# A change to a kernel

A Trainium2 kernel in raw Bass. Each change is traced through the code before it is run; then its result is given, and at the end why.

## The inputs

From the reference program:

~~~python
D_MODEL = 1024
BATCH = 1
SEQ = 256
DEPTH = 2
CHUNK = 64
N_A_LAYERS = DEPTH // 2
N_B_LAYERS = DEPTH - N_A_LAYERS
GMLP_BLOCK = 128
GMLP_WIDTH = D_MODEL
GMLP_GROUPS = 8
GMLP_GROUP_DIM = GMLP_WIDTH // GMLP_GROUPS
N_HEADS = 16
HEAD_DIM = D_MODEL // N_HEADS
LEFT_CHUNKS = 8
BAND = (LEFT_CHUNKS + 1) * CHUNK
PAD = LEFT_CHUNKS * CHUNK
REL_CLIP = 128
REL_SIZE = 2 * REL_CLIP + 1
D_FF = ((8 * D_MODEL // 3 + 127) // 128) * 128
CONV_WIDTH = 3
EPS = 1e-6
NEG_INF = -1e30
PLE_DIM = 256
SB_HEADS = 8
SB_HEAD_DIM = 64
SB_WIDTH = SB_HEADS * SB_HEAD_DIM
RW_HEADS = 8
RW_HEAD_DIM = 64
RW_WIDTH = RW_HEADS * RW_HEAD_DIM
RW_DECAY_LORA = 64
RW_AAA_LORA = 64
RW_GATE_LORA = 160
RW_GN_EPS = 64e-5
RW_IN = 3 * RW_WIDTH + RW_DECAY_LORA + RW_AAA_LORA + RW_GATE_LORA
HYB_IN = 3 * SB_WIDTH + RW_IN
HYB_OUT = SB_WIDTH + RW_WIDTH
MLA_HEADS = 16
MLA_NOPE = 64
MLA_ROPE = 32
MLA_V = 64
MLA_Q_RANK = 384
MLA_KV_RANK = 256
MLA_DOWN = MLA_Q_RANK + MLA_KV_RANK + MLA_ROPE
def setup_inputs(seed=0):
    out = dict(first_inputs(seed))
    for name, value in second_inputs(seed + 1).items():
        if name != "x":
            out[name + "_2"] = value
    return out
def setup_inputs(seed=0):
    import zlib
    import numpy as np
    out = dict(_drawn_inputs(seed))
    spreads = {}
    factors = {'a_v_norm_g': 5.007,
     'a_b_s': 7.592,
     'kv_norm_g': 8.0,
     'b_norm_g': 8.0,
     'f_conv_b': 5.26,
     'ffn_conv_b_2': 8.0,
     'ple_gate_norm_2': 5.866,
     'rw_a0_2': 4.227,
     'rw_k_k_2': 2.999,
     'rw_ln_w_2': 3.168,
     'rw_ln_b_2': 8.0,
     'mla_q_norm_2': 8.0,
     'mla_kv_norm_2': 5.198}
    for name, (base, spread) in spreads.items():
        noise = np.random.default_rng([zlib.crc32(name.encode()), seed]).standard_normal(out[name].shape)
        drawn = base * np.exp(spread * noise) if base else spread * noise
        out[name] = __import__('jax').numpy.asarray(drawn.astype(out[name].dtype))
    for name, factor in factors.items():
        out[name] = (out[name] * factor).astype(out[name].dtype)
    return out
~~~

## The kernel

This version passes the check below. Parts that the changes do not touch are left out, as marked.

~~~python
from contextlib import ExitStack
import numpy as np
import concourse.bass as bass
from concourse import mybir
F32 = mybir.dt.float32
F32R = mybir.dt.float32r
I32 = mybir.dt.int32
ALU = mybir.AluOpType
ACT = mybir.ActivationFunctionType
AX_X = mybir.AxisListType.X
P = 128
T = 256
D = 1024
KD = D // P
FF = 2816
KF = FF // P
# ... lines 17 to 28 left out
MLA_SCALE = 96 ** -0.5
DECAY = -float(np.exp(np.float64(-0.5)))
_PLAN = [("gm_u", 2), ("gm_v", 4), ("gm_w", 2), ("gm_o", 4), ("up0", 22), ("dn0", 11),
         ("at_k", 4), ("at_q", 4), ("at_v", 4), ("at_o", 4), ("up1", 22), ("dn1", 11),
         ("hy", 14), ("hy_o", 4), ("up2", 22), ("dn2", 11), ("pl_p0", 1), ("pl_g0", 4),
         ("ml_d", 3), ("ml_k", 2), ("ml_v", 1), ("ml_q", 3), ("ml_o", 4),
         ("up3", 22), ("dn3", 11), ("pl_p1", 1), ("pl_g1", 4)]
C0, NCH = {}, 0
for _name, _n in _PLAN:
    C0[_name] = NCH
    NCH += _n
_VECS = [("a_norm", 8), ("a_vnorm", 8), ("kv_norm", 8), ("b_norm", 8), ("f_norm0", 8), ("f_norm1", 8),
         ("cw0", 132), ("cw1", 132), ("cb0", 44), ("cb1", 44), ("fin1", 8),
         ("at_norm0", 8), ("at_norm1", 8), ("ff_norm0", 8), ("ff_norm1", 8),
# ... lines 43 to 46 left out
         ("eps", 1), ("gn_eps", 1), ("freq", 1), ("turn", 1), ("phase", 1), ("ln256", 1)]
VC, NV = {}, 0
for _name, _n in _VECS:
# ... lines 50 to 65 stand in the diff
BESIDE = 8
def source(c):
    if c < 2:
# ... lines 69 to 75 left out
    if c in (C0["hy"] + 9, C0["hy"] + 10):
        return 2 * C0["hy"] + 19 - c
# ... lines 78 to 84 left out
LOOPED = ((2, C0["at_q"] // RING), ((C0["at_o"] + RING - 1) // RING, (C0["hy"] + 9) // RING),
          ((C0["hy"] + 10) // RING + 1, C0["ml_d"] // RING),
# ... lines 87 to 91 left out
def build(nc, stream, x_t, vecs, wst, bsp, rel, hyc, w0, lora, mlc, pos, p_t, out):
    with ExitStack() as ctx:
        def sem(name):
            return ctx.enter_context(nc.semaphore(name))
        def sb(name, shape, dt=F32, where=ctx):
            return where.enter_context(nc.sbuf_tensor(name, shape, dt))
        raw = [sb(f"raw{i}", [P, CHUNK]) for i in range(RING)]
        w_hi = [sb(f"w_hi{i}", [P, CHUNK], F32R) for i in range(RING)]
        w_lo = [sb(f"w_lo{i}", [P, CHUNK], F32R) for i in range(RING)]
        hT = sb("hT", [P, KD, T])
# ... lines 102 to 107 stand in the diff
        xB = sb("xB", [P, KD, 2, T], F32R)
        with ExitStack() as ph:
            xt = sb("xt", [P, KD, T], where=ph)
# ... lines 111 to 117 left out
            with ExitStack() as f:
                uT = sb("uT", [P, KD, T], where=f)
                vnat = sb("vnat", [P, 2, D], where=f)
# ... lines 121 to 126 left out
            with ExitStack() as f:
                at_qT = sb("at_qT", [P, KD, T], where=f)
                at_k = sb("at_k", [P, KD, T], where=f)
                at_v = sb("at_v", [P, 2, D], where=f)
# ... lines 131 to 134 left out
            with ExitStack() as f:
# ... lines 136 to 138 left out
                ml_v = sb("ml_v", [P, 2, D], where=f)
# ... lines 140 to 148 left out
            xt_flat = xt[:].rearrange("p k t -> p (k t)")
# ... lines 150 to 159 left out
            with ExitStack() as f:
                hcon = sb("hcon", [P, HCON], where=f)
                w0_wlal = sb("w0_wlal", [P, 768], where=f)
# ... lines 163 to 168 stand in the diff
            slot += [sb(f"slot{i}", [P, RBLK, T], where=f) for i in range(12, 16)]
        w0b, wlal = w0_wlal[:, 0:512], w0_wlal[:, 512:768]
# ... lines 171 to 177 left out
        ps = ctx.enter_context(nc.psum_tensor("ps", [P, 8, 512], F32))
        eye, ones = eye_ones[:, 0:P], eye_ones[:, P:2 * P]
        def half(bank, h):
            return ps[:, bank, T * h:T * h + T]
        def col(name, j=0, n=1):
            return vec[:, VC[name] + j:VC[name] + j + n]
        def dcol(name, j, off):
            if isinstance(j, int):
                return col(name, off + j)
# ... lines 187 to 202 left out
        h_updated = sem("h_updated")
        sq_made = sem("sq_made")
        ss_summed = sem("ss_summed")
# ... lines 206 to 211 stand in the diff
        raw_hi = sem("raw_hi")
        raw_lo = sem("raw_lo")
        raw_scaled = sem("raw_scaled")
        dve_own = sem("dve_own")
        act_own = sem("act_own")
# ... lines 217 to 258 left out
        def wait_mat(eng, i, n, but=None):
            for order, s in ((BY_ACT, mat_act), (BY_DVE, mat_dve)):
                if i in order and s is not but:
                    eng.wait_ge(s, sum(EVACS.get(j, 1) * 2 for j in order[:order.index(i)]) + n)
# ... lines 263 to 266 left out
            return slot[(1, 0, 2)[i]][:, b, :]
        def hy_bank(g):
# ... lines 269 to 274 stand in the diff
            return slot[i][:].rearrange("p b t -> p (b t)")
        class Own:
            def __init__(self, eng, s):
                self.eng, self.s, self.n = eng, s, 0
            def mark(self, ins):
                ins.then_inc(self.s, 1)
                self.n += 1
                return self.n
            def wait(self, n=None):
                self.eng.wait_ge(self.s, self.n if n is None else n)
        class Chunk:
            def __init__(self, first, it=None):
                self.first, self.it, self.slot = first, it, first % RING
            def count(self, more):
                return self.first + more if self.it is None else self.it * RING + (self.first + more)
            def landed(self):
                n = 16 * (self.first // RING + 1)
                return n if self.it is None else self.it * 16 + n
            def ahead(self):
                if self.it is None and self.first + AHEAD >= NCH:
                    return None
                return Chunk(self.first + AHEAD, self.it)
# ... lines 297 to 301 left out
        def wait_up(eng, g):
            if g in ends_chunk:
                eng.wait_ge(chunk_used, ends_chunk[g] + 1)
            else:
                eng.wait_ge(up_done, g + 1 - sum(e < g for e in ends_chunk))
        @block.sync
        def _(sp):
# ... lines 309 to 312 left out
            for b in range(2):
                sp.dma_start(hT[:, 2 * b:2 * b + 2], x_t[:, 2 * b:2 * b + 2]).then_inc(x_landed[b], 16)
            sp.dma_start(*half_chunk(0, 1)).then_inc(raw_landed[0], 16)
            for b in range(2, 4):
                sp.dma_start(hT[:, 2 * b:2 * b + 2], x_t[:, 2 * b:2 * b + 2]).then_inc(x_landed[b], 16)
# ... lines 318 to 336 left out
            for b in range(4):
                sp.wait_ge(xt_made, FINAL_XT + 2 * b + 2)
                sp.dma_start(out[:, 2 * b:2 * b + 2], xt[:, 2 * b:2 * b + 2]).then_inc(stored, 16)
            sp.wait_ge(stored, 64)
        @block.gpsimd
        def _(pool):
            def add_squares(n):
                pool.wait_ge(sq_made, 4 * n + 2)
                nc.gpsimd.tensor_tensor(xt[:, 0:2, :], xt[:, 0:2, :], xt[:, 2:4, :], ALU.add).then_inc(sq_added, 1)
                if n in FOLDED:
                    pool.wait_ge(sq_made, 4 * n + 3)
                    pool.wait_ge(sq_added, ADDED_BY[n] + 1)
                    nc.gpsimd.tensor_tensor(xt[:, 0:2, :], xt[:, 0:2, :], xt[:, 4:6, :], ALU.add).then_inc(sq_added, 1)
            nc.gpsimd.memset(wsT[:, 0, :], 0.0).then_inc(cleared, 1)
            add_squares(N_GM)
            pool.wait_ge(sq_added, ADDED_BY[N_GM] + 2)
            pool.wait_ge(gm_landed, 32)
            nc.gpsimd.memset(wsT[64:128, :, 0:64], 0.0).then_inc(gm_masked, 1)
            add_squares(N_FF0)
            add_squares(N_AT)
            pool.wait_ge(h_updated, 8)
            pool.dma_start(at_bias[:], rel).then_inc(bias_landed, 16)
            pool.wait_ge(sq_added, ADDED_BY[N_AT] + 2)
# ... lines 360 to 366 stand in the diff
            add_squares(N_HY)
# ... lines 368 to 374 stand in the diff
            pool.dma_start(ml_pos[:], bass.AP(pos.tensor, 0, [[0, P], [1, T]])).then_inc(ml_landed, 16)
# ... lines 376 to 382 stand in the diff
        @block.scalar
        def _(act):
            own = Own(act, act_own)
# ... lines 386 to 391 left out
            def inverse_root(dst, sums, width, made):
                own.mark(nc.scalar.activation(dst, sums, ACT.Ln, bias=col("eps"), scale=1.0 / width))
                own.wait()
                nc.scalar.activation(dst, dst, ACT.Exp, scale=-0.5).then_inc(made, 1)
# ... lines 396 to 402 stand in the diff
                    nc.scalar.preload_act_table_set("natural_log_exp_and_others")
                act.wait_ge(h_updated, 4 * (n - 1) + b + 1)
                if n in EARLY:
                    round_early(n, b)
                nc.scalar.activation(xt[:, 2 * b:2 * b + 2, :], hT[:, 2 * b:2 * b + 2, :],
                                     ACT.Square).then_inc(sq_made, 1)
            def square_norm(n):
                for b in range(4):
                    square(n, b)
                root_norm(n)
            def root_norm(n):
                act.wait_ge(ss_summed, n + 1)
                inverse_root(rs[:], half(4, 0), D, rs_made)
            def round_unit(o, dst, u):
                lo, hi = UNITS[u]
                act.wait_ge(xt_made, 8 * o + hi)
                nc.scalar.activation(dst[:, lo:hi, 0, :], xt[:, lo:hi, :], ACT.Copy).then_inc(x_hi_made, 1)
# ... lines 420 to 422 left out
            def split_and_square(name, n):
# ... lines 424 to 429 left out
                root_norm(n)
            def ffn(f, n):
                c0, base, both = C0[f"up{f}"], PAIRS * f, f < 2
                goff = KF if both else 0
                def linear(acc, bank, q, off):
                    for b in range(2):
                        j = 2 * q + b if isinstance(q, int) else q * 2 + b
                        last = nc.scalar.activation(acc[:, b, :], half(bank, b), ACT.Identity,
                                                    bias=dcol(f"cb{f}", j, off),
                                                    scale=dcol(f"cw{f}", j, off + 2 * (goff + KF)))
# ... lines 440 to 521 left out
            def square_x(b):
                nc.scalar.activation(xt[:, 2 * b:2 * b + 2, :], hT[:, 2 * b:2 * b + 2, :], ACT.Square).then_inc(sq_made, 1)
# ... lines 524 to 533 left out
            own.wait()
# ... lines 535 to 538 left out
            own.wait()
# ... lines 540 to 558 left out
            nc.scalar.activation(vnat[:, 1, :], vnat[:, 1, :], ACT.Copy, scale=gm_rs[:, 1:2]).then_inc(gm_scaled, 1)
# ... lines 560 to 578 left out
            def qkv_copy(g):
                act.wait_ge(chunk_used, C0["at_k"] + g + 1)
                two = ps[:, g if g < 4 else g % 2, :].rearrange("p (b t) -> p b t", b=2)
                if g < 4:
                    ins = nc.scalar.activation(at_k[:, 2 * g:2 * g + 2, :], two, ACT.Copy)
                elif g < 8:
                    ins = nc.scalar.activation(at_qT[:, 2 * (g - 4):2 * (g - 4) + 2, :], two, ACT.Copy, scale=0.125)
                else:
                    ins = nc.scalar.activation(at_v[:, :, T * (g - 8):T * (g - 7)], two, ACT.Copy)
                ins.then_inc(qkv_evac, 1)
            for g in range(5):
                if g >= early:
                    split_hi(Chunk(C0["at_k"] + g).ahead())
                else:
                    act.wait_ge(raw_scaled, SCALED_AT[N_AT] + g + 1)
# ... lines 594 to 633 left out
            round_o(0, 6)
            round_o(0, 7)
# ... lines 636 to 647 stand in the diff
                if u >= 2:
                    act.wait_ge(after_made, u - 1)
                buf, z = sb_l[u % 2][:], ps[:, 4 + 2 * (u % 2):6 + 2 * (u % 2), 0:384]
                own.mark(nc.scalar.activation(buf, z, ACT.Abs))
                own.wait()
                own.mark(nc.scalar.activation(buf, buf, ACT.Exp, scale=-1.0))
                own.wait()
# ... lines 655 to 661 left out
            def decay(dst, i, sign):
                cums = ps[:, 2:6, :].rearrange("p b (t i n) -> p b t i n", t=2, i=2)
                nc.scalar.activation(slot[dst][:].rearrange("p b (t n) -> p b t n", t=2), cums[:, :, :, i, :], ACT.Exp,
                                     scale=sign).then_inc(decay_made, 1)
            def hy_copy(g):
                act.wait_ge(chunk_used, c0 + g + 1)
                if g < EARLY[N_HY][1]:
                    act.wait_ge(raw_scaled, SCALED_AT[N_HY] + g + 1)
                two = ps[:, hy_bank(g), :].rearrange("p (b t) -> p b t", b=2)
                if g < 8:
                    for b in range(2 if g < 7 else 1):
                        last = nc.scalar.activation(mixed_block(2 * g + b), half(hy_bank(g), b), ACT.Copy,
                                                    scale=om_mu[:, 2 * g + b:2 * g + b + 1])
                    last.then_inc(hy_lin, 1)
                elif g in (8, 10):
                    nc.scalar.activation(sb_q[:, g - 8:g - 6, :], two, ACT.Copy, scale=0.125).then_inc(hy_evac, 1)
# ... lines 678 to 696 left out
            nc.scalar.activation(slot[9][:], slot[8][:], ACT.Square).then_inc(kk_sq, 1)
# ... lines 698 to 710 left out
            own.wait()
            nc.scalar.activation(slot[9][:], slot[9][:], ACT.Exp, scale=-0.5, bias=col("ln256")).then_inc(kk_rn, 1)
# ... lines 713 to 766 left out
            for b in range(2):
                act.wait_ge(yc_made, b + 1)
                nc.scalar.activation(slot[13][:, 2 * b:2 * b + 2, :], slot[12][:, 2 * b:2 * b + 2, :],
                                     ACT.Square).then_inc(y_sq, 1)
            for b in range(2):
# ... lines 772 to 775 left out
                own.wait()
                nc.scalar.activation(slot[14][:, 2 * b:2 * b + 2, :], slot[14][:, 2 * b:2 * b + 2, :], ACT.Exp,
                                     scale=-0.5).then_inc(y_rstd, 1)
# ... lines 779 to 792 left out
            def ple(i):
# ... lines 794 to 797 left out
                for b in range(4):
# ... lines 799 to 802 left out
                    nc.scalar.activation(pl_sq[:, 2 * b:2 * b + 2, :], ps[:, b, :].rearrange("p (b t) -> p b t", b=2),
                                         ACT.Square).then_inc(e_evac, 1)
# ... lines 805 to 807 left out
                for g in range(4):
# ... lines 809 to 812 left out
                    if g >= 2:
                        act.wait_ge(h_updated, 4 * (n if i == 0 else n) + g - 1)
# ... lines 815 to 828 left out
            def latent(s):
                act.wait_ge(raw_scaled, SCALED_AT[N_ML] + s + 1)
# ... lines 831 to 833 left out
                nc.scalar.activation(xt[:, b:b + n, :], two, ACT.Square).then_inc(c_evac, 1)
                if s < 2:
                    nc.scalar.activation(xA[:, 3 + s, 0, :], half(s, 1 - s), ACT.Copy,
                                         scale=col("c_norm", s)).then_inc(kv_hi, 1)
# ... lines 838 to 840 left out
            def round_latent(k, nth):
                act.wait_ge(c_made, nth)
                nc.scalar.activation(xA[:, k if k < 3 else k + 2, 0, :], xt[:, k, :], ACT.Copy).then_inc(c_hi, 1)
# ... lines 844 to 847 left out
            def q_copy(m):
                wait_up(act, 12 + m)
                for i in range(2):
                    last = nc.scalar.activation(ml_q[64 * i:64 * i + 64, m, :], half(m % 2, i)[0:64], ACT.Copy,
                                                scale=-MLA_SCALE)
# ... lines 853 to 914 left out
        def _(dve):
            own = Own(dve, dve_own)
            def link(ins):
                own.mark(ins)
                own.wait()
            def split_lo(c):
                if c is None:
                    return
                dve.wait_ge(hi_made, c.count(1))
                nc.vector.tensor_tensor(w_lo[c.slot][:], raw[c.slot][:], w_hi[c.slot][:].bitcast(F32),
                                        ALU.subtract).then_inc(lo_made, 1)
            def root(n):
                dve.wait_ge(rs_made, n + 1)
            def fold_squares(n):
                dve.wait_ge(sq_made, 4 * n + 4)
                dve.wait_ge(sq_added, ADDED_BY[n] + 2)
                nc.vector.tensor_tensor(xt[:, 6:8, :], xt[:, 6:8, :], xt[:, 0:2, :], ALU.add).then_inc(sq_folded, 1)
            def refine(y, sums, width, tmp):
                link(nc.vector.tensor_tensor(tmp, y, y, ALU.mult))
                link(nc.vector.scalar_tensor_tensor(out=tmp, in0=sums, scalar=EPS * width, in1=tmp, op0=ALU.add, op1=ALU.mult))
                link(nc.vector.tensor_scalar(tmp, tmp, -0.5 / width, 1.5, ALU.mult, ALU.add))
                link(nc.vector.tensor_tensor(y, y, tmp, ALU.mult))
            def rest_x(o, dst, u):
                lo, hi = UNITS[u]
                dve.wait_ge(x_hi_made, 5 * o + u + 1)
                nc.vector.tensor_tensor(dst[:, lo:hi, 1, :], xt[:, lo:hi, :], dst[:, lo:hi, 0, :].bitcast(F32),
                                        ALU.subtract).then_inc(x_lo_made, 1)
            def rope_angles():
# ... lines 943 to 948 left out
                link(nc.vector.tensor_copy(ml_ang, ml_pos[:]))
                link(nc.vector.tensor_scalar(ml_ang, ml_ang, col("freq"), None, ALU.mult))
                link(nc.vector.tensor_scalar(ml_n, ml_ang, 1.0 / two_pi, col("turn"), ALU.mult, ALU.add))
                link(nc.vector.tensor_scalar(ml_n, ml_n, magic, None, ALU.add))
                link(nc.vector.tensor_scalar(ml_n, ml_n, magic, None, ALU.subtract))
                for c in (c1, c2, c3):
                    link(nc.vector.scalar_tensor_tensor(out=ml_ang, in0=ml_n, scalar=-c, in1=ml_ang, op0=ALU.mult, op1=ALU.add))
                link(nc.vector.tensor_scalar(ml_ang, ml_ang, col("phase"), None, ALU.add))
                lim = 3.1415925
                nc.vector.tensor_scalar(ml_ang, ml_ang, lim, -lim, ALU.min, ALU.max).then_inc(cs_arg, 1)
# ... lines 959 to 965 stand in the diff
                rest_x(o, dst, 4)
            def rest_early(n, b):
# ... lines 968 to 974 stand in the diff
            def scale_early(n, i, c, bank):
                dve.wait_ge(chunk_used, c + 1)
                two = ps[:, bank, :].rearrange("p (b t) -> p b t", b=2)
                nc.vector.tensor_tensor(two, two, rs[:].unsqueeze(1).broadcast_to([P, 2, T]),
                                        ALU.mult).then_inc(raw_scaled, 1)
            def add_quarter(b, bank):
                nc.vector.tensor_tensor(hT[:, 2 * b:2 * b + 2, :], hT[:, 2 * b:2 * b + 2, :],
                                        ps[:, bank, :].rearrange("p (b t) -> p b t", b=2),
                                        ALU.add).then_inc(h_updated, 1)
            def add_projection(name, n, banks=(4, 5, 6, 7)):
                for g in range(4):
# ... lines 986 to 988 left out
                    if g:
                        rest_early(n, g - 1)
                rest_early(n, 3)
                fold_squares(n)
                split_lo(Chunk(C0[name] + 4).ahead())
            def ffn(f, n):
# ... lines 995 to 999 left out
                def convolve(acc, bank, q, off, nth):
                    for b in range(2):
                        j = q * 2 + b
                        nc.vector.scalar_tensor_tensor(out=acc[:, b, 2:T], in0=half(bank, b)[:, 0:T - 2],
                                                       scalar=dcol(f"cw{f}", j, off), in1=acc[:, b, 2:T],
                                                       op0=ALU.mult, op1=ALU.add).then_inc(tap_done, 1)
                    for b in range(2):
                        j = q * 2 + b
                        dve.wait_ge(tap_done, q * taps + (tap0 + nth + b + 1))
                        last = nc.vector.scalar_tensor_tensor(out=acc[:, b, 1:T], in0=half(bank, b)[:, 0:T - 1],
                                                              scalar=dcol(f"cw{f}", j, off + nblk),
                                                              in1=acc[:, b, 1:T], op0=ALU.mult, op1=ALU.add)
# ... lines 1012 to 1064 left out
                for b in range(4):
# ... lines 1066 to 1070 left out
                    if n + 1 in EARLY and b:
                        rest_early(n + 1, b - 1)
                if n + 1 in EARLY:
# ... lines 1074 to 1079 stand in the diff
            def biased_max(a, m, bias, sign):
                dve.wait_ge(scored, KD * a + m + 1)
                if m >= 3:
                    dve.wait_ge(prob_turned, KD * a + m - 2)
                pr, st = probs[a][m % 3], stats[a]
                for i in range(2):
                    for t, (lo, hi) in enumerate(((0, P), (P, 384))):
                        n = 4 * m + 2 * i + t
                        last = nc.vector.tensor_tensor_reduce(pr[:, i, lo:hi], ps[:, 4 + i, lo:hi], bias(i, t), sign, 3e38,
                                                              ALU.add, ALU.min, st[:, 0, n:n + 1])
                last.then_inc(max_made, 1)
            def normalise(a, m):
                dve.wait_ge(exp_made, KD * a + m + 1)
                pr, st = probs[a][m % 3], stats[a]
                link(nc.vector.reciprocal(st[:, 2, 4 * m:4 * m + 4], st[:, 1, 4 * m:4 * m + 4]))
# ... lines 1095 to 1108 left out
            rest_early(N_GM, 0)
            rest_early(N_GM, 1)
# ... lines 1111 to 1113 left out
            rest_early(N_GM, 2)
            rest_early(N_GM, 3)
# ... lines 1116 to 1130 left out
            def v_sums(g):
                dve.wait_ge(gm_evac, g + 3)
                for t in range(2):
# ... lines 1134 to 1136 left out
                    own.wait()
# ... lines 1138 to 1141 left out
            nc.vector.tensor_reduce(gm_rs[:, 2:4], gm_sum[:].rearrange("p (t g) -> p t g", t=2), AX_X,
                                    ALU.add).then_inc(gm_sums, 1)
# ... lines 1144 to 1146 left out
            for k in range(KD):
# ... lines 1148 to 1161 left out
                nc.vector.tensor_tensor(xt[:, k, :], xt[:, k, :], uT[:, k, :], ALU.mult).then_inc(xt_made, 1)
# ... lines 1163 to 1176 left out
            scale_early(N_AT, 0, C0["at_k"], 0)
            scale_early(N_AT, 1, C0["at_k"] + 1, 1)
            split_lo(Chunk(C0["at_k"] + 1).ahead())
            scale_early(N_AT, 2, C0["at_k"] + 2, 2)
# ... lines 1181 to 1215 left out
            rest_o(0, 6)
            rest_o(0, 7)
# ... lines 1218 to 1238 stand in the diff
            tri = h_tri.unsqueeze(1).unsqueeze(1).broadcast_to([P, 2, 2, P])
            def logs(u):
# ... lines 1241 to 1244 left out
                link(nc.vector.scalar_tensor_tensor(out=sb_ls[u % 2][:], in0=z, scalar=0.0, in1=sb_l[u % 2][:],
                                                    op0=ALU.min, op1=ALU.subtract))
                link(nc.vector.tensor_tensor(sb_l[u % 2][:], sb_ls[u % 2][:], z, ALU.subtract))
                nc.vector.tensor_tensor(diagonal(sb_l[u % 2]), diagonal(sb_l[u % 2]), tri, ALU.mult).then_inc(log_made, 1)
            def add_after(u):
                dve.wait_ge(after_made, u + 1)
                nc.vector.tensor_tensor(sb_ls[u % 2][:], sb_ls[u % 2][:],
                                        ps[:, 4 + 2 * (u % 2):6 + 2 * (u % 2), 0:384], ALU.add).then_inc(arg_made, 1)
# ... lines 1253 to 1259 left out
            def shift(g):
                dve.wait_ge(hy_lin, g + 1)
                for b in range(2 if g < 7 else 1):
                    dst = mixed_block(2 * g + b)
                    last = nc.vector.scalar_tensor_tensor(out=dst[:, 1:T], in0=half(hy_bank(g), b)[:, 0:T - 1],
                                                          scalar=col("rw_mu", 2 * g + b), in1=dst[:, 1:T],
                                                          op0=ALU.mult, op1=ALU.add)
                last.then_inc(hy_mixed, 1)
            dve.wait_ge(hy_landed, 32)
            scale_early(N_HY, 0, c0, 0)
            scale_early(N_HY, 1, c0 + 1, 1)
            shift(0)
            shift(1)
            scale_early(N_HY, 2, c0 + 2, 2)
# ... lines 1274 to 1278 left out
            for b in range(RBLK):
                last = nc.vector.tensor_scalar(slot[8][:, b, :], slot[1][:, b, :], col("rw_kk", b), None, ALU.mult)
# ... lines 1281 to 1283 left out
            for t in range(2):
                dve.wait_ge(w_proj, t + 1)
                nc.vector.tensor_tensor(flat(3)[:, 512 * t:512 * t + 512], ps[:, 2 + t, :], w0b, ALU.add).then_inc(w_arg, 1)
# ... lines 1287 to 1300 left out
            own.wait()
# ... lines 1302 to 1352 left out
            def with_eye(i, dst, factor):
                for b in range(2):
                    dve.wait_ge(mat_done, 2 * i + b + 1)
                    nc.vector.scalar_tensor_tensor(out=part(dst, b), in0=halves(i, b), scalar=float(factor),
                                                   in1=wide(eye64), op0=ALU.mult, op1=ALU.add).then_inc(mat_dve, 1)
# ... lines 1358 to 1369 left out
            for b in range(2):
                nc.vector.scalar_tensor_tensor(out=part(11, b), in0=part(10, b), scalar=-1.0, in1=wide(eye64),
                                               op0=ALU.mult, op1=ALU.add).then_inc(imdt_made, 1)
# ... lines 1373 to 1378 stand in the diff
            split_lo(Chunk(c0 + 13).ahead())
            split_lo(Chunk(C0["hy_o"]).ahead())
# ... lines 1381 to 1383 left out
            for c in range(NRCH):
# ... lines 1385 to 1396 left out
                else:
                    link(nc.vector.tensor_tensor(states[c % 2], states[(c - 1) % 2], small(2), ALU.add))
# ... lines 1399 to 1403 left out
            for b in range(2):
                dve.wait_ge(y_rstd, b + 1)
                for k in (2 * b, 2 * b + 1):
                    own.mark(nc.vector.scalar_tensor_tensor(out=slot[15][:, k, :], in0=slot[12][:, k, :],
                                                            scalar=col("rw_lnw", k), in1=slot[14][:, k, :], op0=ALU.mult,
                                                            op1=ALU.mult))
                own.wait()
                for k in (2 * b, 2 * b + 1):
                    own.mark(nc.vector.scalar_tensor_tensor(out=slot[15][:, k, :], in0=slot[15][:, k, :],
                                                            scalar=col("rw_lnb", k), in1=slot[9][:, k, :], op0=ALU.add,
                                                            op1=ALU.add))
                own.wait()
# ... lines 1416 to 1422 left out
            co = C0["hy_o"]
            for g in range(4):
# ... lines 1425 to 1430 stand in the diff
            rest_early(N_FF2, 3)
            fold_squares(N_FF2)
            split_lo(Chunk(co + 3).ahead())
            root(N_FF2)
            scale_x(OUT_FF2, xB, "ff_norm0")
            ffn(2, N_FF2)
            def ple(i):
                n, o = (N_PL0, OUT_PL0) if i == 0 else (N_PL1, OUT_PL1)
                c0 = C0[f"pl_p{i}"]
                root(n)
                scale_x(o, xA, f"pl_gnorm{i}")
                for evacs, to, by in ((2, 0, 2), (4, 4, 6), (4, 4, 0)):
                    dve.wait_ge(e_evac, 4 * i + evacs)
                    if by == 0:
                        own.wait()
                    added = nc.vector.tensor_tensor(pl_sq[:, to:to + 2, :], pl_sq[:, to:to + 2, :],
                                                    pl_sq[:, by:by + 2, :], ALU.add)
                    if by:
                        own.mark(added)
# ... lines 1450 to 1452 left out
                for k in range(KD):
                    own.mark(nc.vector.scalar_tensor_tensor(out=pl_e[:, k, :], in0=half(k // 2, k % 2),
                                                            scalar=col(f"pl_norm{i}", k), in1=pl_rb[:], op0=ALU.mult,
                                                            op1=ALU.mult))
                own.wait()
                for g in range(4):
# ... lines 1459 to 1462 left out
                    link(nc.vector.tensor_tensor(pl_sg[g % 2][:], pl_sg[g % 2][:], pl_e[:, 2 * g:2 * g + 2, :], ALU.mult))
                    nc.vector.tensor_tensor(hT[:, 2 * g:2 * g + 2, :], hT[:, 2 * g:2 * g + 2, :], pl_sg[g % 2][:],
                                            ALU.add).then_inc(h_updated, 1)
                    if g == 1:
                        split_lo(Chunk(c0 + 3).ahead())
                    if n + 1 in EARLY and g:
                        rest_early(n + 1, g - 1)
                if n + 1 in EARLY:
                    rest_early(n + 1, 3)
# ... lines 1472 to 1480 left out
            def scale_latent(j, nth):
                dve.wait_ge(c_rs, nth)
                refine(ml_rs[j], half(4 + j, 0), (384, 256)[j], ml_pr[1][:, 0, 0:T])
                for k in ((0, 1, 2), (3, 4))[j]:
                    gain = col("q_norm", k) if j == 0 else col("c_norm", k - 3)
                    nc.vector.scalar_tensor_tensor(out=xt[:, k, :], in0=ml_c[:, k, :], scalar=gain, in1=ml_rs[j],
                                                   op0=ALU.mult, op1=ALU.mult).then_inc(c_made, 1)
            def rest_latent(k, nth):
                dve.wait_ge(c_hi, nth)
                x = xA[:, k if k < 3 else k + 2]
                nc.vector.tensor_tensor(x[:, 1, :], xt[:, k, :], x[:, 0, :].bitcast(F32), ALU.subtract).then_inc(c_lo, 1)
# ... lines 1492 to 1566 left out
            add_projection("ml_o", N_FF3, O_BANK)
            root(N_FF3)
            scale_x(OUT_FF3, xB, "ff_norm1")
            ffn(3, N_FF3)
            ple(1)
            root(N_FIN2)
            for k in range(KD):
                nc.vector.scalar_tensor_tensor(out=xt[:, k, :], in0=hT[:, k, :], scalar=col("fin2", k), in1=rs[:],
                                               op0=ALU.mult, op1=ALU.mult).then_inc(xt_made, 1)
        @block.tensor
        def _(pe):
# ... lines 1578 to 1585 left out
            def plain(out, lhsT, rhs, start=True, stop=True):
                return nc.tensor.matmul(out, lhsT, rhs, start=start, stop=stop, skip_group_check=True)
            def weight(c, i, n=1):
                return w_hi[c.slot][:, P * i:P * (i + n)], w_lo[c.slot][:, P * i:P * (i + n)]
# ... lines 1590 to 1616 stand in the diff
                for k in range(KD):
                    if k in between:
                        between[k]()
# ... lines 1620 to 1717 left out
            wide_chunk(in_halves[0], 0, xA, early_ready(N_GM), {4: lambda: pe.wait_ge(lo_made, 1)})
# ... lines 1719 to 1781 left out
            early_pair(N_AT, Chunk(c0), Chunk(c0 + 1), 5)
            wide_chunk(Chunk(c0 + 2), 2, early_tile(N_AT))
# ... lines 1784 to 1802 left out
                pe.wait_ge(o_lo, k + 1)
            wide_chunk(Chunk(C0["at_o"]), 4, xA, ready_o, {2: lambda: mixes(6, 7)})
# ... lines 1805 to 1812 stand in the diff
                    pe.wait_ge(decay_made, 3)
                elif u == 1:
# ... lines 1815 to 1823 left out
            def stick_after(u):
                pe.wait_ge(log_made, u + 1)
                for i in range(2):
                    bank = 4 + 2 * (u % 2) + i
                    plain(ps[:, bank, 0:384], h_after, sb_l[u % 2][:, i, :], stop=False)
                    last = plain(ps[:, bank, P:T], ones, sb_l[u % 2][:, i, T:384], start=False)
# ... lines 1830 to 1840 left out
            c0 = C0["hy"]
# ... lines 1842 to 2007 left out
            def ple(i):
# ... lines 2009 to 2021 left out
                def e_sums():
                    pe.wait_ge(e_folded, i + 1)
                    plain(half(5, 1), ones, pl_sq[:, 4, :], True, False)
                    plain(half(5, 1), ones, pl_sq[:, 5, :], False, True).then_inc(e_ss, 1)
# ... lines 2026 to 2159 left out
                        last.then_inc(chunk_used, 1)
            for g in range(2, 4):
                wide_chunk(Chunk(C0["ml_o"] + g), O_BANK[g], xB)
# ... lines 2163 to 2169 stand in the diff
def _chunks(blocks):
    return blocks.transpose(0, 2, 1, 3).reshape(-1, P, CHUNK)
# ... lines 2172 to 2174 left out
def _by_rows(w):
    n = w.shape[0] // 256
    return w.reshape(n, 2, P, D).transpose(0, 2, 1, 3).reshape(n, P, CHUNK)
# ... lines 2178 to 2183 left out
def _constants():
    i = np.arange(P)
    s = np.arange(64)
    eye, ones = np.eye(P), np.ones((P, P))
    after = (i[:, None] > i[None, :])
# ... lines 2189 to 2197 left out
    hyc = np.concatenate([eye, ones, after, tri, head, head / 64.0, cum, cum_x] + small, 1)
# ... lines 2199 to 2280 left out
~~~

## The check

Each version is built for the chip and then run in the instruction-level simulator with its race detector on. The run must end, and the outputs must be finite and agree with the reference within bounds. A version can fail by a data race, a semaphore race, a deadlock, NaN or inf, wrong values, a read of memory that it has not written, or a refusal by the build. The simulator fills memory that was never written with NaN and refuses most reads of bytes that still belong to an earlier tile. The race detector takes semaphore waits and drains, with what follows from them, as order. Queue order serves between TensorE's matmuls and transposes, except in the row-tile case below; on another engine it does not order a compute instruction's write after an earlier compute instruction's read, whatever the distance. It also counts as data races, when nothing orders them, two engines on one PSUM bank and 32-partition quadrant, reads included; two matmuls from different row tiles of one tiling mode into one bank and quadrant; and two Pool instructions in which different Q7 cores both read or both write the same 16 partitions, the cores being counted from each operand's start partition. A wait on an engine's compute instruction covers its earlier compute instructions. Most reads of SBUF or PSUM bytes last written under another tensor's name are refused, padding included.

## Change 1, to the kernel above

~~~diff
--- before.py
+++ after.py
@@ -50,16 +50,15 @@
     VC[_name] = NV
     NV += _n
 OUT_GATED, OUT_FF0, OUT_KV, OUT_Q, OUT_FF1, OUT_HY, OUT_FF2, OUT_PL0, OUT_FF3, OUT_PL1 = range(10)
-N_GM, N_FF0, N_AT, N_FF1, N_FIN1, N_HY, N_FF2, N_PL0, N_ML, N_FF3, N_PL1, N_FIN2 = range(12)
+N_GM, N_FF0, N_AT, N_FF1, N_HY, N_FF2, N_PL0, N_ML, N_FF3, N_PL1, N_FIN2 = range(11)
 EARLY = {N_GM: ("a_norm", 4), N_FF0: ("f_norm0", 2), N_AT: ("kv_norm", 3), N_FF1: ("f_norm1", 2), N_HY: ("at_norm0", 3),
          N_FF2: ("ff_norm0", 2), N_ML: ("at_norm1", 3), N_FF3: ("ff_norm1", 2)}
 EARLY_AT = {n: i for i, n in enumerate(EARLY)}
 SCALED_AT = {n: sum(c for m, (_, c) in EARLY.items() if m < n) for n in EARLY}
-FOLDED = tuple(n for n in range(12) if n not in (N_FIN1, N_FIN2))
-ADDED_BY = {n: sum(2 if m in FOLDED else 1 for m in range(n)) for n in range(12)}
+FOLDED = tuple(range(N_FIN2))
+ADDED_BY = {n: sum(2 if m in FOLDED else 1 for m in range(n)) for n in range(11)}
 FOLD_AT = {n: i for i, n in enumerate(FOLDED)}
 FINAL_XT = 8 * 10
-FILL = (3, 9)
 GATE_BANK = (4, 6, 7, 5)
 K_BANK, V_BANK, O_BANK = (0, 1, 2, 3, 7, 0, 1, 2), (3, 7, 0, 1), (0, 1, 6, 7)
 UNITS = ((0, 1), (1, 2), (2, 4), (4, 6), (6, 8))
@@ -102,6 +101,7 @@
         vec = sb("vec", [P, NV])
         eye_ones = sb("eye_ones", [P, 2 * P])
         rs = sb("rs", [P, T])
+        hy_gain = sb("hy_gain", [P, KD])
         with ExitStack() as f:
             sb("xB_early", [P, 4, 2, T], where=f)
             xB_late = sb("xB_late", [P, 4 * 2 * T], where=f)
@@ -163,6 +163,7 @@
                 gl = sb("gl", [P, 2, T], where=f)
                 pend = sb("pend", [P, RBLK, NRCH], where=f)
                 om_mu = sb("om_mu", [P, 15], where=f)
+                fin_rs = sb("fin_rs", [P, T], where=f)
                 slot = [sb(f"slot{i}", [P, RBLK, T], where=f) for i in range(12)]
         with ExitStack() as f:
             lora_w = sb("lora_w", [P, 4, 512], where=f)
@@ -206,6 +207,8 @@
         sq_added = sem("sq_added")
         sq_folded = sem("sq_folded")
         rs_made = sem("rs_made")
+        fin_sq, fin_folded, fin_summed, fin_made, fin_mean, fin_scaled = [
+            sem(n) for n in ("fin_sq", "fin_folded", "fin_summed", "fin_made", "fin_mean", "fin_scaled")]
         xt_made = sem("xt_made")
         x_hi_made = sem("x_hi_made")
         x_lo_made = sem("x_lo_made")
@@ -269,6 +272,8 @@
             return g if g < 4 else g % 2
         def product_bank(i, b):
             return (2 * i + b) % 3 if i < BESIDE else 2 * ((i + 2) % 4) + b
+        def early_gain(n, k):
+            return hy_gain[:, k:k + 1] if n == N_HY else col(EARLY[n][0], k)
         def early_tile(n):
             return xB if n in (N_FF1, N_HY, N_ML) else xA
         def flat(i):
@@ -360,7 +365,6 @@
             pool.wait_ge(bias_landed, 16)
             nc.gpsimd.memset(at_bias[0:64, :, 192:256], NEG).then_inc(bias_ready, 1)
             add_squares(N_FF1)
-            add_squares(N_FIN1)
             pool.wait_ge(h_updated, 16)
             pool.dma_start(hcon[:], hyc[:, 2 * P:]).then_inc(hy_landed, 16)
             pool.dma_start(w0b, bass.AP(w0.tensor, 0, [[0, P], [1, 512]])).then_inc(hy_landed, 16)
@@ -368,7 +372,7 @@
             pool.wait_ge(x_lo_made, 5 * (OUT_HY + 1))
             pool.dma_start(lora_w[:], lora).then_inc(lora_landed, 16)
             add_squares(N_FF2)
-            pool.wait_ge(h_updated, 24)
+            pool.wait_ge(h_updated, 20)
             pool.dma_start(pl_in[:], p_t[0]).then_inc(p_landed, 16)
             pool.wait_ge(hid_lo, 3 * PAIRS)
             pool.dma_start(ml_con[:], mlc).then_inc(ml_landed, 16)
@@ -376,7 +380,7 @@
             add_squares(N_PL0)
             add_squares(N_ML)
             add_squares(N_FF3)
-            pool.wait_ge(h_updated, 36)
+            pool.wait_ge(h_updated, 32)
             pool.dma_start(pl_in[:], p_t[1]).then_inc(p_landed, 16)
             add_squares(N_PL1)
             add_squares(N_FIN2)
@@ -396,7 +400,7 @@
             def round_early(n, b):
                 for k in (2 * b, 2 * b + 1):
                     last = nc.scalar.activation(early_tile(n)[:, k, 0, :], hT[:, k, :], ACT.Copy,
-                                                scale=col(EARLY[n][0], k))
+                                                scale=early_gain(n, k))
                 last.then_inc(raw_hi, 1)
             def square(n, b, preload=True):
                 if b == 0 and preload:
@@ -636,12 +640,17 @@
             split_and_square("at_o", N_FF1)
             round_x(OUT_FF1, xA)
             ffn(1, N_FF1)
-            square_norm(N_FIN1)
             c0 = C0["hy"]
             for b in range(4):
                 square(N_HY, b)
+                for k in (2 * b, 2 * b + 1):
+                    last = nc.scalar.activation(slot[2 + k // 4][:, k % 4, :], hT[:, k, :], ACT.Square, scale=col("fin1", k))
+                last.then_inc(fin_sq, 1)
             split_hi(Chunk(c0).ahead())
-            root_norm(N_HY)
+            act.wait_ge(ss_summed, N_HY + 1)
+            inverse_root(fin_rs[:], half(4, 0), D, fin_made)
+            act.wait_ge(fin_mean, 1)
+            inverse_root(rs[:], rs[:], 1, rs_made)
             round_x(OUT_HY, xA)
             def log_parts(u):
                 act.wait_ge(z_made, u + 1)
@@ -959,7 +968,8 @@
             rest_after = {2: 0, 3: 1, 5: 2, 7: 3}
             def scale_x(o, dst, gain):
                 for k in range(KD):
-                    nc.vector.scalar_tensor_tensor(out=xt[:, k, :], in0=hT[:, k, :], scalar=col(gain, k), in1=rs[:],
+                    nc.vector.scalar_tensor_tensor(out=xt[:, k, :], in0=hT[:, k, :],
+                                                   scalar=early_gain(N_HY, k) if o == OUT_HY else col(gain, k), in1=rs[:],
                                                    op0=ALU.mult, op1=ALU.mult).then_inc(xt_made, 1)
                     if k in rest_after:
                         rest_x(o, dst, rest_after[k])
@@ -968,7 +978,7 @@
                 dve.wait_ge(raw_hi, 4 * EARLY_AT[n] + b + 1)
                 for k in (2 * b, 2 * b + 1):
                     last = nc.vector.scalar_tensor_tensor(out=early_tile(n)[:, k, 1, :], in0=hT[:, k, :],
-                                                          scalar=col(EARLY[n][0], k),
+                                                          scalar=early_gain(n, k),
                                                           in1=early_tile(n)[:, k, 0, :].bitcast(F32), op0=ALU.mult,
                                                           op1=ALU.subtract)
                 last.then_inc(raw_lo, 1)
@@ -1074,6 +1084,13 @@
                     rest_early(n + 1, 3)
                 if n + 1 in FOLDED:
                     fold_squares(n + 1)
+                if n + 1 == N_HY:
+                    dve.wait_ge(fin_sq, 4)
+                    for i in (2, 3):
+                        own.mark(nc.vector.tensor_tensor(slot[i][:, 0:2, :], slot[i][:, 0:2, :], slot[i][:, 2:4, :], ALU.add))
+                    own.wait()
+                    nc.vector.tensor_tensor(slot[2][:, 0:2, :], slot[2][:, 0:2, :], slot[3][:, 0:2, :],
+                                            ALU.add).then_inc(fin_folded, 1)
                 split_lo(Chunk(d0 + PAIRS - 1).ahead())
                 if n + 1 == N_AT:
                     split_lo(Chunk(C0["at_k"]).ahead())
@@ -1218,21 +1235,19 @@
             add_projection("at_o", N_FF1)
             root(N_FF1)
             scale_x(OUT_FF1, xA, "f_norm1")
+            link(nc.vector.tensor_tensor(hy_gain[:], col("fin1", 0, KD), col("at_norm0", 0, KD), ALU.mult))
             ffn(1, N_FF1)
-            root(N_FIN1)
-            for k in range(KD):
-                ins = nc.vector.scalar_tensor_tensor(out=hT[:, k, :], in0=hT[:, k, :], scalar=col("fin1", k), in1=rs[:],
-                                                     op0=ALU.mult, op1=ALU.mult)
-                if k % 2:
-                    ins.then_inc(h_updated, 1)
+            c0 = C0["hy"]
+            dve.wait_ge(ss_summed, N_HY + 1)
+            dve.wait_ge(fin_made, 1)
+            dve.wait_ge(fin_summed, 1)
+            link(nc.vector.scalar_tensor_tensor(out=rs[:], in0=half(4, 1), scalar=1.0 / D, in1=fin_rs[:], op0=ALU.mult,
+                                                op1=ALU.mult))
+            nc.vector.tensor_tensor(rs[:], rs[:], fin_rs[:], ALU.mult).then_inc(fin_mean, 1)
+            split_lo(Chunk(c0).ahead())
             nc.vector.tensor_scalar(om_mu[:], col("rw_mu", 0, 15), -1.0, 1.0, ALU.mult, ALU.add).then_inc(mu_ready, 1)
-            dve.wait_ge(h_updated, 20)
-            for b in range(4):
-                rest_early(N_HY, b)
-            fold_squares(N_HY)
-            c0 = C0["hy"]
-            split_lo(Chunk(c0).ahead())
             root(N_HY)
+            link(nc.vector.tensor_tensor(rs[:], rs[:], fin_rs[:], ALU.mult))
             scale_x(OUT_HY, xA, "at_norm0")
             def diagonal(tile):
                 return tile[:].rearrange("p h (b q) -> p h b q", b=3)[:, :, 0:3:2, :]
@@ -1373,6 +1388,9 @@
             with_eye(8, 2, 1)
             with_eye(10, 7, 1)
             split_lo(Chunk(c0 + 12).ahead())
+            for k in range(KD):
+                nc.vector.scalar_tensor_tensor(out=hT[:, k, :], in0=hT[:, k, :], scalar=col("fin1", k), in1=fin_rs[:],
+                                               op0=ALU.mult, op1=ALU.mult).then_inc(fin_scaled, 1)
             with_eye(14, 7, -1)
             with_eye(16, 15, 1)
             with_eye(18, 4, 1)
@@ -1425,6 +1443,8 @@
                 if g == 1 or g == 2:
                     split_lo(Chunk(co + g).ahead())
                 dve.wait_ge(chunk_used, co + g + 1)
+                if g == 0:
+                    dve.wait_ge(fin_scaled, KD)
                 add_quarter(g, 4 + g)
                 if g:
                     rest_early(N_FF2, g - 1)
@@ -1590,27 +1610,27 @@
             def keep_clock(n, bank=6):
                 for _ in range(n):
                     plain(ps[:, bank, 0:P], ones, ones)
-            def sum_quarters(n, quarters, idle=True):
+            def sum_quarters(n, quarters):
                 for b in quarters:
                     if b == 1:
                         continue
                     if b == 0:
                         pe.wait_ge(sq_added, ADDED_BY[n] + 1)
                     else:
-                        if b == 3 and idle:
-                            keep_clock(FILL[0])
                         pe.wait_ge(sq_made, 4 * n + b + 1)
                     for k in (2 * b, 2 * b + 1):
                         last = plain(half(4, 0), ones, xt[:, k, :], k == 0, k == KD - 1)
                 if b == 3:
                     last.then_inc(ss_summed, 1)
-                    if idle:
-                        keep_clock(FILL[1])
             in_halves = Chunk(0), Chunk(1)
             def sum_folded(n):
                 pe.wait_ge(sq_folded, FOLD_AT[n] + 1)
                 plain(half(4, 0), ones, xt[:, 6, :], True, False)
                 plain(half(4, 0), ones, xt[:, 7, :], False, True).then_inc(ss_summed, 1)
+                if n == N_HY:
+                    pe.wait_ge(fin_folded, 1)
+                    plain(half(4, 1), ones, slot[2][:, 0, :], False, False)
+                    plain(half(4, 1), ones, slot[2][:, 1, :], False, True).then_inc(fin_summed, 1)
             def wide_chunk(c, bank, x, ready=None, between={}, blocks=2):
                 if c not in in_halves:
                     pe.wait_ge(lo_made, c.count(1))
@@ -1805,8 +1825,6 @@
             for g in range(1, 4):
                 wide_chunk(Chunk(C0["at_o"] + g), 4 + g, xA)
             ffn(1, N_FF1, OUT_FF1, xA)
-            keep_clock(10, 3)
-            sum_quarters(N_FIN1, range(4))
             def stick_scores(u):
                 pe.wait_ge(hy_evac, 2 if u < 2 else 4)
                 if u == 0:
@@ -2163,7 +2181,7 @@
             ffn(3, N_FF3, OUT_FF3)
             ple(1)
             keep_clock(12)
-            sum_quarters(N_FIN2, (2, 3), idle=False)
+            sum_quarters(N_FIN2, (2, 3))
 def _cols(v):
     v = np.asarray(v).reshape(-1)
     return v.reshape(-1, P).T
~~~

### Trace

1. The diff, in order.
 - Constants: N_FIN1 is removed, so N_HY=4, N_FF2=5, N_PL0=6, N_ML=7, N_FF3=8, N_PL1=9, N_FIN2=10. FOLDED, ADDED_BY and FILL change.
 - Buffers and semaphores: `hy_gain` [P,8] and `fin_rs` [P,T] are added, with six `fin_*` semaphores and `early_gain`.
 - Pool: one `add_squares` goes; the h_updated targets 24 and 36 become 20 and 32.
 - ACT: weighted squares go to slot[2] and slot[3]; `fin_rs` is made from bank 4 half 0; `rs` gets a second root.
 - DVE: gains come from `hy_gain`; slots 2 and 3 are folded; `hy_gain` is made before `ffn(1)`; the final norm of hT is replaced by arithmetic on `rs`, and hT is scaled later, with `fin_scaled`.
 - PE: idle fills go, `sum_folded(N_HY)` gains two matmuls into bank 4 half 1, and `sum_quarters(N_FIN1)` goes.

2. Do the counts still meet? h_updated rises by 4 for each residual: GM 4, FF0 8, AT 12, FF1 16, HY 20, FF2 24, PL0 28, ML 32. `square(N_HY, b)` waits for 4*3+b+1 = 13..16, the four FF1 updates. `square(N_FF2, b)` waits for 17..20, the `hy_o` updates. Pool's 20 follows `hy_o`, and its 32 follows `ml_o`. In `ple`, 4*6+g-1 is 25 at g=2, the first PL0 update. These agree.

3. FOLDED is range(10). ADDED_BY[N_HY] = 8 with four folded norms before it; Pool adds two per folded norm and one for FIN2. sq_made is 16 before N_HY and 20 after. FOLD_AT[N_HY]=4, so PE waits for sq_folded 5. `ffn` on DVE has `if n + 1 in FOLDED: fold_squares(n + 1)`, which for N_FF1 now gives that fifth increment, and the old later `fold_squares(N_HY)` is gone. ss_summed and rs_made each get one increment for N_HY, making 5. Closed.

4. Is `hy_gain` written before its reads? DVE makes it through `link(...)` before `ffn(1)`, so its own later reads are behind an own.wait. ACT reads it in `round_early` after h_updated 13, raised by a later DVE instruction, which covers the earlier write. The operands are [P,1] F32 SBUF scalars on ACT and DVE, which is legal.

5. Are the early tiles consistent? The N_HY tile is xB, while `ffn(1)` reads xA only after its first pair. rest_early(N_HY, 0..3) now runs inside ffn through `n + 1 in EARLY`, for b=1,2,3 and then the last one. raw_hi is 4*EARLY_AT+b+1 with EARLY_AT=4, giving 17..20. The removed explicit loop is replaced exactly. Whether the hidden buffer of ffn shares bytes with xB or slots 2 and 3 stands in lines left out.

6. Is the arithmetic right? Let r1 be fin_rs. Half 1 of bank 4 sums (h*fin1)^2. `rs = half(4,1)/D * fin_rs`, linked, then times fin_rs, gives the mean square of the final-normed x. ACT takes Ln(rs+eps) and Exp(-0.5 ...) with width 1. DVE multiplies the result by fin_rs, and scale_x applies fin1*at_norm0. This equals the two norms in sequence. The fin_mean wait orders ACT's in-place root after DVE, and `root(N_HY)` orders DVE's product after ACT.

7. The slot fold: fin_sq reaches 4 after k=0..7, with `slot[2 + k // 4]` filling slots 2 and 3. DVE waits for 4, adds blocks 0:2 and 2:4 of each with marks, waits, then adds both and raises fin_folded. Later ACT writes to slot 2 stand behind fin_mean, which follows DVE's fin_summed wait, which follows PE's reads. Closed.

8. The accumulation bits in bank 4: `plain(half(4, 0), ones, xt[:, 6, :], True, False)` clears the whole 2 KiB bank's bits, as the Trainium skill page on PSUM states. The second matmul sets only columns 0..255. `plain(half(4, 1), ones, slot[2][:, 0, :], False, False)` finds columns 256..511 clear and overwrites; the next one adds. The value is sound without a second start.

9. Who may be in bank 4 during those two matmuls? PE's order is: matmul on xt 6, matmul on xt 7 with `.then_inc(ss_summed, 1)`, `pe.wait_ge(fin_folded, 1)`, matmul into half(4,1), matmul into half(4,1) with fin_summed. ACT's order is: squares with fin_sq 4, split_hi, `act.wait_ge(ss_summed, N_HY + 1)`, then `inverse_root(fin_rs[:], half(4, 0), D, fin_made)`, whose Ln reads bank 4, all 128 partitions. Both touch bank 4, all four quadrants.

10. Is there an edge from PE's half-1 matmuls to ACT's Ln? ACT waits for ss_summed 5, raised by the matmul before them; a wait covers earlier instructions, not later ones. ACT does not wait for fin_summed before the Ln. The `fin_mean` wait comes only after it, so no edge in that direction.

11. Is there an edge from the Ln to the matmuls? PE waits only for fin_folded. DVE raises it after fin_sq 4, which ACT raised before the Ln. fin_made is waited for by DVE in the later block, not before fin_folded and not by PE. The split_hi before the Ln concerns a weight chunk and precedes the read, so whatever its hidden wait is, it could order the Ln only after work on weight chunks. Its slot's earlier use is of a chunk before c0+AHEAD. Could that wait be on a PE chunk issued after `sum_folded(N_HY)`? That chunk index would be c0+AHEAD-RING, below c0 with AHEAD less than RING, so it belongs to the FF1 down projection, before PE's sum over FF1's result. No edge.

12. In time the overlap is also plausible: sq_folded is raised, then DVE runs three more adds before fin_folded, while ACT starts its Ln about when ss_summed arrives. The columns differ, 0..255 against 256..511, but the Trainium skill page on PSUM says collision is by bank and 32-partition quadrant, disjoint columns included.

13. DVE's read of half(4,1) waits for ss_summed, fin_made and fin_summed, so it stands after both ACT and PE. The later hT scaling reads and writes the same elements in place. ACT's reads of hT for N_HY precede fin_made. The g==0 wait for fin_scaled 8 orders add_quarter after it. These close.

14. Ranking: the PE write into bank 4 half 1 against ACT's Ln read of bank 4 half 0 has no order on any schedule. Shared bytes under the slots cannot be judged from printed lines, and the counts and values hold. The forecast is a data race reported as a PSUM bank conflict at the N_HY norm.

Verdict before the run: it fails with a data race (chance of passing: 10 in 100).

### Result

The version failed with a data race.

~~~text
PsumBankConflict: PSUM bank conflict (core 0): PE WRITE(ps) and the earlier Activation READ(ps) both use PSUM bank 4, partitions 0-31, and nothing orders them: the earlier instruction is Activation instruction #414 and engine PE is only synchronized with Activation instructions through #412.
Prior Instruction I-1371 : ACT Activation wait:S[ss_summed]>=5 out=[dt.float32@fin_rs_set:[[256, 128], [1, 256]]] in=[dt.float32@ps_set+2048:[[4096, 128], [1, 256]], dt.float32@vec_set+700:[[706, 128], [1, 1]], 0.0009765625, 0] func=ActivationFunctionType.Ln  update:S[act_own]++1
Current Instruction I-8632 :  PE Matmult wait:S[fin_folded]>=1 out=[dt.float32@ps_set+2304:[[4096, 128], [1, 256]]] in=[dt.float32@slot2_set:[[1024, 128], [1, 256]], dt.float32@eye_ones_set+128:[[256, 128], [1, 128]]] start_tensor_calc=False stop_tensor_calc=False tile_size=(128, 128) tile_position=(0, 0) 
~~~

## Trying a fix

Steps 9 to 12 found it. Activation #414 (I-1371), waiting for ss_summed>=5, reads bank 4 half 0; PE's I-8632, waiting for fin_folded>=1, writes half 1, and PE knows Activation only through #412. ACT has to wait for fin_summed before its Ln.

~~~diff
--- before.py
+++ after.py
@@ -649,4 +649,5 @@
             split_hi(Chunk(c0).ahead())
             act.wait_ge(ss_summed, N_HY + 1)
+            act.wait_ge(fin_summed, 1)
             inverse_root(fin_rs[:], half(4, 0), D, fin_made)
             act.wait_ge(fin_mean, 1)
~~~

fin_summed rises with PE's last matmul into half 1, so ACT's Ln stands after both halves. No cycle arises: PE needs only fin_folded, which DVE raises from fin_sq 4, and ACT raised that earlier. DVE already waits for fin_made before its read of bank 4, and no count changes. The remaining risk is a fault the stop hid, such as bytes shared by fin_rs or the slots, or values after the delayed scaling of hT. Chance of passing: 77 in 100.

The patched version passed the check.

The run confirms that no unordered pair in bank 4 remains in the simulator, and the risks that the forecast named did not appear; the patched version was not run on a chip. The patch cures the fault. It gives up the overlap of ACT's Ln with PE's two `half(4, 1)` matmuls. `sum_folded` could be mended instead, with `ss_summed` raised on the last matmul there, which gives up the same overlap.

## Why change 1 failed

The deciding rule is that two engines must not access one PSUM bank and 32-partition quadrant when nothing orders them, reads included; it stands in the check, and the Trainium skill's PSUM page rules out such accesses at the same time. Before the change, `sum_folded` wrote nothing into the bank after the matmul that raises `ss_summed`, so that wait was enough.

A chip would be harmed whenever the accesses overlap in time: the page reports `PSUM_COLLISION` and mostly wrong read data.

The trace in hindsight. The forecast was right. Steps 9 and 10 decided it together with the point of step 11 that PE waits only for `fin_folded`, and these hold. The rest of step 11, on `split_hi`, leans on left-out lines: the index c0+AHEAD-RING follows from the printed `Chunk`, but the body of `split_hi` and the values of AHEAD and RING are not printed; the message settles that doubt, since it reports nothing ordering the two accesses. Step 12's timing estimate is not needed for the verdict. Step 5 left open whether `ffn` shares bytes with xB or slots 2 and 3; that the patched version passes, with these buffers unchanged, shows that the check finds no fault in any such sharing.

To carry over. When matmuls are appended after the one that signals a PSUM bank complete, check that every other engine's access to that bank in the same 32-partition quadrants is ordered against each of them, even where the columns differ.
